# A change to a kernel

A Trainium2 kernel in raw Bass. Each change is traced through the code before it is run; then its result is given, and at the end why.

## The inputs

From the reference program:

~~~python
D_MODEL = 1024
BATCH = 1
SEQ = 256
DEPTH = 2
GRID_W = 64
CTX_LEN = 256
D_FF = 2816
FFN_RES = 0.5
N_MOD = 9
RMS_EPS = 1e-6
NA_HEADS = 8
NA_HEAD_DIM = 64
NA_WIDTH = NA_HEADS * NA_HEAD_DIM
NA_KH = 8
NA_KW = 16
SC_WIDTH = D_MODEL // 2
AB_IN = 3 * NA_WIDTH + 3 * SC_WIDTH
AB_OUT = NA_WIDTH + SC_WIDTH
HY_WIDTH = D_MODEL
HY_EMB = 33
HY_BANDS = (HY_EMB - 1) // 2
HY_FFN = 64
HY_TARGET = 1e-2
HY_FAST_PCT = 0.3
HY_SLOW_PCT = 1.5
N_EVEN = (DEPTH + 1) // 2
N_ODD = DEPTH // 2
kernel_name = 'hybrid_na_shortconv_hyena_dit'
_drawn_inputs = setup_inputs
def setup_inputs(seed: int = 0) -> dict:
    key = jax.random.key(seed)
    ks = jax.random.split(key, 26)
    f32 = jnp.float32
    nrm = lambda k, shape: jax.random.normal(k, shape, f32)
    lin = lambda k, shape, fan_in: nrm(k, shape) * fan_in ** -0.5
    return {
        'x': nrm(ks[0], (BATCH, SEQ, D_MODEL)),
        'c': nrm(ks[1], (BATCH, D_MODEL)),
        'ctx': nrm(ks[2], (BATCH, CTX_LEN, D_MODEL)),
        'c_ctx': nrm(ks[3], (D_MODEL,)),
        'w_mod': 0.5 * lin(ks[4], (DEPTH, D_MODEL, N_MOD * D_MODEL), D_MODEL),
        'b_mod': 0.02 * nrm(ks[5], (DEPTH, N_MOD * D_MODEL)),
        'norm_g': 1.0 + 0.05 * nrm(ks[6], (DEPTH, 6, D_MODEL)),
        'ffn_w_gate': lin(ks[7], (DEPTH, 2, D_MODEL, D_FF), D_MODEL),
        'ffn_w_up': lin(ks[8], (DEPTH, 2, D_MODEL, D_FF), D_MODEL),
        'ffn_w_down': lin(ks[9], (DEPTH, 2, D_FF, D_MODEL), D_FF),
        'ab_w_in': lin(ks[10], (N_EVEN, D_MODEL, AB_IN), D_MODEL),
        'na_rpb': 0.1 * nrm(ks[11], (N_EVEN, NA_HEADS, 2 * NA_KH - 1, 2 * NA_KW - 1)),
        'sc_conv_w': lin(ks[12], (N_EVEN, 3, SC_WIDTH), 3),
        'ab_w_out': lin(ks[13], (N_EVEN, AB_OUT, D_MODEL), AB_OUT),
        'hy_w_in': lin(ks[14], (N_ODD, D_MODEL, 3 * HY_WIDTH), D_MODEL),
        'hy_short_w': lin(ks[15], (N_ODD, 3, 3 * HY_WIDTH), 3),
        'hy_f_w1': lin(ks[16], (N_ODD, HY_EMB, HY_FFN), HY_EMB),
        'hy_f_b1': 0.02 * nrm(ks[17], (N_ODD, HY_FFN)),
        'hy_f_w2': lin(ks[18], (N_ODD, HY_FFN, HY_FFN), HY_FFN),
        'hy_f_b2': 0.02 * nrm(ks[19], (N_ODD, HY_FFN)),
        'hy_f_w3': lin(ks[20], (N_ODD, HY_FFN, HY_FFN), HY_FFN),
        'hy_f_b3': 0.02 * nrm(ks[21], (N_ODD, HY_FFN)),
        'hy_f_w4': lin(ks[22], (N_ODD, HY_FFN, 2 * HY_WIDTH), HY_FFN),
        'hy_sin_freq': 1.0 + 0.1 * nrm(ks[23], (N_ODD, HY_FFN)),
        'hy_bias': 0.5 * nrm(ks[24], (N_ODD, HY_WIDTH)),
        'hy_w_out': lin(ks[25], (N_ODD, HY_WIDTH, D_MODEL), HY_WIDTH),
    }
def setup_inputs(seed=0):
    import zlib
    import numpy as np
    out = dict(_drawn_inputs(seed))
    spreads = {}
    factors = {'na_rpb': 31.813,
     'hy_f_b1': 5.879,
     'hy_f_b2': 5.167,
     'hy_f_b3': 6.319,
     'ctx': 8.0,
     'c_ctx': 5.461}
    for name, (base, spread) in spreads.items():
        noise = np.random.default_rng([zlib.crc32(name.encode()), seed]).standard_normal(out[name].shape)
        drawn = base * np.exp(spread * noise) if base else spread * noise
        out[name] = __import__('jax').numpy.asarray(drawn.astype(out[name].dtype))
    for name, factor in factors.items():
        out[name] = (out[name] * factor).astype(out[name].dtype)
    return out
~~~

## The kernel

This version passes the check below. Parts that the changes do not touch are left out, as marked.

~~~python
import math
from contextlib import ExitStack
import numpy as np
import concourse.bass as bass
from concourse import mybir
F32 = mybir.dt.float32
F32R = mybir.dt.float32r
ACT = mybir.ActivationFunctionType
ALU = mybir.AluOpType
AX = mybir.AxisListType
P = 128
D = 1024
T = 256
KT = D // P
# ... lines 15 to 17 left out
HEADS = 8
DH = 64
GRID_W = 64
# ... lines 21 to 44 left out
LAT, CTX = 0, 1
AHEAD = 4
DUAL_TURNS = 6
# ... lines 48 to 53 left out
JOB_L = [AHEAD, 20, 28, 34]
# ... lines 55 to 67 left out
NORMS = [(PRE, 0, LAT, 0, 0, 1), (PRE, 0, CTX, 0, 0, 1),
# ... lines 69 to 75 left out
NTH = [sum(n[0] == NORMS[q][0] for n in NORMS[:q]) for q in range(len(NORMS))]
HI_ORDER = (2, 0, 1, 3, 6, 4, 5, 7)
# ... lines 78 to 84 left out
S_SHORT = S_CONV + 12
# ... lines 86 to 99 left out
def mod_count(layer, block, stream):
    t = COLS.index((layer, block, 1, stream))
    return t // 2 + 1 if t < BATCH_0[0] else AHEAD + sum(t >= t0 for t0 in BATCH_0[:3])
def is_gate(job):
    return job[1] in GATE_NORM
def job_row(job):
    return next(batch.index(job) for batch in BATCHES if job in batch)
def program(nc, wstream, wmod, cvec_in, bmod, gate_rows, small, x_in, ctx_in, rpb, mask_in, ident_in, turn_in, zfeat, fw1, fw2,
            fw3, fw4, fcols, window_in, dft_in, out):
# ... lines 109 to 114 stand in the diff
            return ctx.enter_context(nc.semaphore(name))
# ... lines 116 to 122 stand in the diff
        cvec = sb("cvec", [P, KT, 2])
        bm = sb("bm", [P, len(COLS) * 4])
        mod = sb("mod", [P, len(COLS) * 4])
        row_sb = sb("row_sb", [WIDE, 512])
        one_in = sb("one_in", [P, 2 * WIDE - 1])
        hot = sb("hot", [P, WIDE], F32R)
        sm = sb("sm", [P, S_COLS])
        coef = sb("coef", [P, len(NORMS), KT])
        pad = sb("pad", [P, 8])
        x_lat = sb("x_lat", [P, 2, D])
        both_hi = sb("h_hi", [P, KT, 2, T], F32R)
        both_lo = sb("h_lo", [P, KT, 2, T], F32R)
# ... lines 135 to 141 stand in the diff
        rstd = sb("rstd", [P, 2 * len(NORMS)])
        diag = sb("diag", [P, 2, P])
        gate_keep = [sb("gate_keep0", [P, D])[:, :], sb("gate_keep1", [P, D])[:, :]]
        ones_mat = sb("ones_mat", [P, P], F32R)
        gated = sb("gated", [P, 2, T])
        act = sb("act", [P, 2, T])
        act_hi = sb("act_hi", [P, 2, T], F32R)
        act_lo = sb("act_lo", [P, 2, T], F32R)
# ... lines 150 to 157 stand in the diff
            v = area[:, at[0]:at[0] + n]
            at[0] += n
            assert at[0] <= 13312
            letters = "abc"[:len(shape)]
            if len(shape) == 1:
                return v
            return v.rearrange(f"p ({' '.join(letters)}) -> p {' '.join(letters)}",
                               **{c: s for c, s in zip(letters, shape)})
        x_ctx = take(2, D)
        act_ctx = take(FT, T)
# ... lines 168 to 175 stand in the diff
        gates = take(3, T)
# ... lines 177 to 182 stand in the diff
        k_s = take(2, D)
        y_f = take(4, D)
# ... lines 185 to 190 stand in the diff
        sin_r = x0[:, 2, :]
        hid = x0[:, 3, :]
        zf = x0[:, 4, :]
        fw = x0[:, 5, :]
# ... lines 195 to 204 left out
        stats = sb("stats", [P, 4, 4])
        acc = ps("acc", [P, 4, 512])
        gu = ps("gu", [P, 2, 512])
        job_p = ps("job_p", [P, 512])
        mean_p = ps("mean_p", [P, 512])
        def region(i):
            return gu[:, i % 2, 0:T]
        def y_tile(t):
            return acc[:, 2 * t:2 * t + 2, :].rearrange("p a b -> p (a b)")
        def columns_of(q, kt):
            bank = [gu[:, 0, :], gu[:, 1, :], mean_p[:, :], gu[:, 0, :]][kt // 2] if q == 3 else acc[:, kt // 2, :]
            return bank[:, (kt % 2) * T:(kt % 2) * T + T]
        def product_b(i):
            return wm[:, 2 * i:2 * i + 2, :]
        def tap_buffer(idx):
            return conv[:, idx % 4, :] if idx < 16 else x0[:, idx - 16, :]
        def inverse_bank(c):
            return [job_p, mean_p][c % 2][:, 0:T]
# ... lines 223 to 231 stand in the diff
        gemv, colsum, mod_ready = sem("gemv_step"), sem("colsum_done"), sem("mod_ready")
        const_in, x_landed, ctx_landed, bias_in = sem("const_in"), sem("x_landed"), sem("ctx_landed"), [sem(f"bias_in{i}") for i in range(4)]
        filt_in, dft_landed = sem("filt_in"), sem("dft_landed")
        made = sem("constants_made")
        c_landed = sem("c_landed")
        alt_landed = [sem("wm_alt_landed0"), sem("wm_alt_landed1")]
        wm_used, row_out, cols_done = sem("wm_used"), sem("row_out"), sem("cols_done")
        total_split, total_done = sem("total_hi_done"), sem("total_lo_done")
        gate_in = [sem(f"gate_in{i}") for i in range(6)]
        gate_free, gate_ready = sem("gate_bank_free"), sem("gate_ready")
        y_done, y_copied, xt_copied = sem("y_done"), sem("y_copied"), sem("xt_copied")
        cs_ready = sem("cs_ready")
        ss_done, root_done, rstd_done = sem("ssum_done"), sem("root_done"), sem("rstd_done")
        coef_done, z_done, x_upd = sem("coef_done"), sem("z_done"), sem("x_updated")
        diag_done, hp_done, zt_done = sem("diag_done"), sem("columns_done"), sem("zt_done")
        hh_done, h_ready = sem("hh_done"), sem("h_ready")
        silu_done, act_mul, act_hi_done, act_lo_done = sem("silu_done"), sem("act_mul"), sem("act_hi_done"), sem("act_lo_done")
        proj_out, conv_step = sem("proj_out"), sem("conv_step")
# ... lines 250 to 256 stand in the diff
        tr_done, un_out, uf_done, yf_step = sem("tr_done"), sem("un_out"), sem("uf_done"), sem("yf_step")
        inv_done, inv_step = sem("inv_done"), sem("inv_step")
        stored = sem("stored")
        X = [x_lat, x_ctx]
        block = ctx.enter_context(nc.Block())
        @block.sync
        def _(sp):
# ... lines 264 to 270 left out
            sp.dma_start(ident[:, :], ident_in).then_inc(const_in, 16)
            sp.dma_start(turn[:, :], turn_in).then_inc(const_in, 16)
# ... lines 273 to 296 left out
        def _(pool):
            def load_job(l, used=None, count=None, dst=wm, sems=wm_landed):
                for part_ in range(4):
                    if used is not None:
                        pool.wait_ge(used, count(part_))
                    src = wmod[l] if isinstance(l, int) else wmod[bass.ds(l, 1)].rearrange("a p k n -> p (a k) n")
                    pool.dma_start(dst[:, 2 * part_:2 * part_ + 2, :],
                                   src[:, 2 * part_:2 * part_ + 2, :]).then_inc(sems[part_ // 2], 16)
            def steps_before(l):
# ... lines 306 to 312 stand in the diff
                    q0 = (r % 2) * GRID_W
                    dst = bias[q0:q0 + GRID_W, h % 4, r // 2, :].rearrange("p (y k) -> p y k", y=ROWS)
                    pool.dma_start(dst, src).then_inc(bias_in[h % 4], 16)
            def mask_bias(h):
                pool.wait_ge(bias_in[h % 4], 64 * (h // 4 + 1))
                v = bias[:, h % 4, :, :].rearrange("p t (y k) -> p (t y) k", y=ROWS)
                nc.gpsimd.tensor_tensor(v, v, mask[:, :].unsqueeze(1).to_broadcast([P, 2 * ROWS, GRID_W]),
                                        ALU.add).then_inc(masked, 1)
            def load_gate(layer, block_, streams=(LAT,)):
                g = GATE_OF[layer, block_]
                for s in streams:
                    pool.dma_start(gate_tile[layer, block_, s],
                                   bass.AP(gate_rows.tensor, gate_rows.offset + 2 * D * g, [[0, P], [1, D]])).then_inc(gate_in[g], 16)
            def load_gain(layer, block_):
                g = GATE_OF[layer, block_]
                pool.dma_start(z_tok[:, GATE_SLOT[g], :],
                               bass.AP(gate_rows.tensor, gate_rows.offset + 2 * D * g + D, [[0, P], [1, D]])).then_inc(gate_in[g], 16)
            load_job(0)
            load_job(1, dst=wm_alt, sems=alt_landed)
            load_job(2, wm_used, lambda part_: 1 + part_ // 2)
            load_job(3, wm_used, lambda part_: 3 + part_ // 2, wm_alt, alt_landed)
            load_job(AHEAD, wm_used, lambda part_: 5 + part_ // 2)
            load_gate(0, 2, (LAT, CTX))
            pool.wait_ge(h_ready, 16)
            load_gain(0, 2)
            with pool.Fori(1, DUAL_TURNS) as i:
                load_job(i + AHEAD, gemv, lambda part_: i * 16 + (2 * part_ - 6))
            pool.wait_ge(gate_ready, 4)
# ... lines 341 to 347 stand in the diff
            for h in range(4):
                load_bias(h)
            for h in range(4):
                mask_bias(h)
# ... lines 352 to 357 stand in the diff
            pool.dma_start(fw[0:HY_FFN, 64:128], fw2).then_inc(filt_in, 16)
            pool.dma_start(fw[0:HY_FFN, 128:192], fw3).then_inc(filt_in, 16)
            pool.dma_start(fc[0:HY_FFN, :], fcols).then_inc(filt_in, 16)
            pool.dma_start(dft, dft_in).then_inc(dft_landed, 16)
# ... lines 362 to 366 left out
            with pool.Fori(JOB_L[1] + 1, JOB_L[2] + 1) as l:
# ... lines 368 to 373 left out
            pool.wait_ge(inv_done, KT)
# ... lines 375 to 380 left out
        def _(a):
            def split_hi(u, phase, first=False):
                turn = u * 16 if isinstance(u, int) else None
                if isinstance(u, int):
                    a.wait_ge(landed[u % RAW], 16 * (u // RAW + 1))
                else:
                    base, i = u.base, u.i
                    a.wait_ge(landed[base % RAW], i * 32 + 16 * (base // RAW + 1))
                if not first:
                    a.wait_ge(pe_done, at_unit(u, -RING + 1))
                nc.scalar.activation(whi[:, phase % RING, :], raw[:, phase % RAW, :], ACT.Copy).then_inc(hi_done, 1)
# ... lines 392 to 401 left out
            def square(q, t):
# ... lines 403 to 407 left out
                elif kind == POST:
                    if t == 0:
                        a.wait_ge(y_done, NTH[q] + 1)
                    else:
                        a.wait_ge(pe_done, Y_END[NTH[q]])
# ... lines 413 to 415 left out
                else:
                    a.wait_ge(x_upd, 2 * NTH[q - 1] + t + 1)
# ... lines 418 to 420 left out
                nc.scalar.activation(root[:, i:i + 1], ssum[:, i:i + 1], ACT.Sqrt, bias=eps[:, 0:1],
                                     scale=1.0 / D).then_inc(root_done, 1)
            def h_his(q, kts=HI_ORDER):
                p = NTH[q]
                _, layer, stream, _, shift, _ = NORMS[q]
                for kt in kts:
                    col = mod_column(layer, shift, stream, kt)
                    if q == 0 or kt // 2 % 2 == 0:
                        a.wait_ge(zt_done, scaled(q, kt))
                        nc.scalar.activation(h_hi[stream][:, kt, :], z[:, kt, :], ACT.Copy).then_inc(hh_done, 1)
                        continue
                    a.wait_ge(coef_done, p + 1)
                    a.wait_ge(mod_ready, mod_count(layer, shift, stream))
                    if q == 1 and kt == kts[0]:
                        a.wait_ge(h_ready, KT)
                    a.wait_ge(hp_done, 4 * p + kt // 2 + 1)
                    nc.scalar.activation(z[:, kt, :], columns_of(q, kt), ACT.Identity, bias=mod[:, col:col + 1],
                                         scale=coef[:, p, kt:kt + 1])
                    nc.scalar.activation(h_hi[stream][:, kt, :], columns_of(q, kt), ACT.Identity, bias=mod[:, col:col + 1],
                                         scale=coef[:, p, kt:kt + 1]).then_inc(hh_done, 1)
# ... lines 441 to 451 left out
            def job_hi(j):
# ... lines 453 to 455 left out
                nc.scalar.activation(total_hi[:, :], part[:, :], ACT.Copy).then_inc(total_split, 1)
            def gate_silu(n, s):
                nc.scalar.activation(gated[:, s, :], gu[:, s, 0:T], ACT.Silu).then_inc(silu_done, 1)
            def act_his(n, s):
                a.wait_ge(act_mul, n + 1)
                nc.scalar.activation(act_hi[:, s, :], act[:, s, :], ACT.Copy).then_inc(act_hi_done, 1)
# ... lines 462 to 474 left out
            def context_his(ft, s, u):
# ... lines 476 to 478 left out
                nc.scalar.activation(act_hi[:, s, :], src, ACT.Copy).then_inc(act_hi_done, 1)
            def copy_y(t):
# ... lines 481 to 484 left out
                nc.scalar.activation(z_tok[:, t, :], y_tile(t), ACT.Copy).then_inc(y_copied, 1)
            def both_turn(u, n, ft, t, last=False):
                for k in range(6):
# ... lines 488 to 499 left out
                    if k in (1, 3):
                        a.wait_ge(act_mul, 2 * s + n + 1)
                        nc.scalar.activation(act_hi[:, s, :], act[:, s, :], ACT.Copy).then_inc(act_hi_done, 1)
# ... lines 503 to 516 left out
            def row(l):
# ... lines 518 to 520 left out
                nc.scalar.activation(row_sb[0:2, :], [job_p, gu[:, 0, :]][l % 2][0:2, :], ACT.Copy).then_inc(row_out, 1)
            def batch_rows(b):
                last = [job for jobs in JOBS for job in jobs].index(BATCHES[b][-1])
                a.wait_ge(colsum, last + 1)
                a.wait_ge(cols_done, AHEAD + b)
                nc.scalar.activation(row_sb[:, :], job_p[0:WIDE, :], ACT.Copy).then_inc(row_out, 1)
# ... lines 527 to 552 left out
            beside = {0: lambda: square(2, 0), 1: lambda: (square(2, 1), batch_rows(0)), 5: lambda: square(3, 0),
                      6: lambda: square(3, 1), 9: lambda: h_his(3, (0, 1)), 10: lambda: h_his(3, (2, 3)),
                      11: lambda: h_his(3, (4, 5)), 13: lambda: h_his(3, (6, 7))}
            for ft in range(FT):
                if ft + 2 < FT:
                    context_his(ft + 2, ft % 2, Unit(U_CD + ft + 2))
                split(Unit(U_CD + ft + RING))
                if ft in beside:
                    beside[ft]()
# ... lines 562 to 578 stand in the diff
                if idx in beside:
                    beside[idx]()
            def exps(h):
                for t in range(2):
# ... lines 583 to 586 left out
                    nc.scalar.activation(prob[:, i % 4, :], scores(i), ACT.Exp, bias=stats[:, i % 4, 1:2],
                                         accum_out=stats[:, i % 4, 2:3]).then_inc(p_exp, 1)
# ... lines 589 to 596 left out
            for t in range(4):
                nc.scalar.activation(v_n[:, t, :], acc[:, t, :], ACT.Copy).then_inc(proj_out, 1)
            for h in range(HEADS):
                for t in range(2):
                    i = 2 * h + t
                    a.wait_ge(pt_done, i + 1)
                    if h >= 2:
                        a.wait_ge(pv_done, h - 1)
                    nc.scalar.activation(prob_t[h % 2][:, :, t * P:(t + 1) * P],
                                         acc[:, t, :].rearrange("p (k q) -> p k q", k=4),
# ... lines 607 to 612 stand in the diff
                        nc.scalar.activation(m_hi[:, 4 + c, :], conv_b[:, c, :], ACT.Copy).then_inc(m_half, 1)
            for c in range(6):
                split(Unit(U_ABO + c + RING))
            load_table(ACT.Sqrt)
# ... lines 617 to 646 left out
            def mixed_hi(c):
                a.wait_ge(inv_step, 2 * c + 2)
                nc.scalar.activation(m_hi[:, c, :], conv[:, c % 4, :], ACT.Copy).then_inc(m_half, 1)
            for idx in range(24):
# ... lines 651 to 654 left out
                nc.scalar.activation(tap_buffer(idx), region(idx), ACT.Copy,
                                     scale=sm[:, S_SHORT + 24 + j:S_SHORT + 25 + j]).then_inc(hy_act, 1)
# ... lines 657 to 659 left out
                if idx in (TR_AT[0] + 1, TR_AT[1] + 1):
                    g = (TR_AT[0] + 1, TR_AT[1] + 1).index(idx)
                    a.wait_ge(tr_done, g + 1)
                    nc.scalar.activation(u_n[:, 0, g * 512:g * 512 + 512], job_p[:, :], ACT.Copy).then_inc(un_out, 1)
                    nc.scalar.activation(u_n[:, 1, g * 512:g * 512 + 512], mean_p[:, :], ACT.Copy).then_inc(un_out, 1)
# ... lines 665 to 678 left out
        def _(v):
            def split(u):
# ... lines 681 to 683 left out
                nc.vector.tensor_tensor(wlo[:, u.base % RING, :], raw[:, u.base % RAW, :],
                                        whi[:, u.base % RING, :].bitcast(F32), ALU.subtract).then_inc(lo_done, 1)
# ... lines 686 to 701 left out
            def job_lo(j, row_):
# ... lines 703 to 706 left out
                nc.vector.tensor_tensor(total_lo[:, :], part[:, :], total_hi[:, :].bitcast(F32),
                                        ALU.subtract).then_inc(total_done, 1)
            def gate_out(j, job):
# ... lines 710 to 714 left out
                nc.vector.tensor_tensor(tile, mean_p[:, :], tile, ALU.add).then_inc(gate_free, 1)
                v.wait_ge(gate_free, n + 1)
                nc.vector.scalar_tensor_tensor(out=tile, in0=tile, scalar=GATE_RES[block_],
                                               in1=z_tok[:, GATE_SLOT[g], half * 512:half * 512 + 512],
                                               op0=ALU.mult, op1=ALU.mult).then_inc(gate_ready, 1)
# ... lines 720 to 747 left out
            def scale(q, t, cols=slice(0, D)):
# ... lines 749 to 778 left out
            def h_los(q, kts=None):
                if kts is not None:
                    for kt in kts:
                        if kt // 2 % 2 == 0:
                            scale_columns(q, kt)
                    for kt in kts:
                        h_lo_of(q, kt)
                    return
                scale_columns(q, 0)
                scale_columns(q, 1)
                h_lo_of(q, 0)
                h_lo_of(q, 1)
                h_lo_of(q, 2)
                scale_columns(q, 4)
                h_lo_of(q, 3)
                scale_columns(q, 5)
                for kt in range(4, KT):
                    h_lo_of(q, kt)
# ... lines 797 to 868 left out
            def context_los(ft, s):
                v.wait_ge(act_hi_done, ft + (FT + 1))
                src = act_ctx[:, ft, :] if isinstance(ft, int) else act_ctx[:, bass.ds(ft, 1), :].rearrange("p a b -> p (a b)")
                nc.vector.tensor_tensor(act_lo[:, s, :], src, act_hi[:, s, :].bitcast(F32),
                                        ALU.subtract).then_inc(act_lo_done, 1)
            def both_turn(u, n, ft, i, dual):
# ... lines 875 to 891 left out
                for k in range(6):
# ... lines 893 to 896 left out
                    if k in (1, 3):
                        v.wait_ge(silu_done, ft + (s + 1))
                        v.wait_ge(pe_done, at_unit(u, k + 1))
                        nc.vector.tensor_tensor(act[:, s, :], gated[:, 0, :], gu[:, 1, 0:T], ALU.mult).then_inc(act_mul, 1)
                        dst = act_ctx[:, ft + s, :] if isinstance(ft, int) \
                            else act_ctx[:, bass.ds(ft + s, 1), :].rearrange("p a b -> p (a b)")
                        nc.vector.tensor_tensor(dst, gated[:, 1, :], gu[:, 1, T:2 * T], ALU.mult).then_inc(act_mul, 1)
# ... lines 904 to 927 left out
            for b in range(4):
                v.wait_ge(hp_done, b + 1)
                nc.vector.tensor_copy(z[:, 2 * b:2 * b + 2, :].rearrange("p a b -> p (a b)"), acc[:, b, :]).then_inc(xt_copied, 1)
# ... lines 931 to 935 left out
            norm_coef(0)
            norm_coef(1)
            first_los()
            split(Unit(RAW))
# ... lines 940 to 945 stand in the diff
                if end is None:
                    both_turn(Unit(6 * i), 4 * i, 2 * i, i, i < DUAL_TURNS)
                else:
                    with v.Fori(i, end) as j:
                        both_turn(Unit(0, j), j * 4, j * 2, j, i < DUAL_TURNS)
            def token_post(q, t):
                reciprocal(q, t)
                scale(q, t)
# ... lines 954 to 963 left out
            def short_conv(c):
                n = 5 * c
                v.wait_ge(proj_out, 4 + 3 * c + 3)
                nc.vector.tensor_tensor(prod[:, 0, :], gates[:, 0, :], gates[:, 1, :], ALU.mult).then_inc(conv_step, 1)
                v.wait_ge(conv_step, n + 1)
                w = [sm[:, S_CONV + 4 * i + c:S_CONV + 4 * i + c + 1] for i in range(3)]
                nc.vector.tensor_scalar(conv_b[:, c, :], prod[:, 0, :], w[1], None, ALU.mult).then_inc(conv_step, 1)
                v.wait_ge(conv_step, n + 2)
                nc.vector.scalar_tensor_tensor(out=conv_b[:, c, 1:T], in0=prod[:, 0, 0:T - 1], scalar=w[0],
                                               in1=conv_b[:, c, 1:T], op0=ALU.mult, op1=ALU.add).then_inc(conv_step, 1)
                v.wait_ge(conv_step, n + 3)
                nc.vector.scalar_tensor_tensor(out=conv_b[:, c, 0:T - 1], in0=prod[:, 0, 1:T], scalar=w[2],
                                               in1=conv_b[:, c, 0:T - 1], op0=ALU.mult, op1=ALU.add).then_inc(conv_step, 1)
                v.wait_ge(conv_step, n + 4)
                nc.vector.tensor_tensor(conv_b[:, c, :], conv_b[:, c, :], gates[:, 2, :], ALU.mult).then_inc(conv_step, 1)
            def maxima(h):
                for t in range(2):
                    i, n = 2 * h + t, soft_of(2 * h + t)
                    v.wait_ge(s_done, i + 1)
                    if i >= 4:
                        v.wait_ge(p_norm, i - 3)
                    nc.vector.tensor_reduce(stats[:, i % 4, 0:1], scores(i), AX.X, ALU.max).then_inc(soft_step, 1)
                    v.wait_ge(soft_step, n + 1)
                    nc.vector.tensor_scalar(stats[:, i % 4, 1:2], stats[:, i % 4, 0:1], -1.0, None, ALU.mult).then_inc(s_max, 1)
# ... lines 988 to 995 stand in the diff
            def pair_out(pair):
                v.wait_ge(pv_done, 2 * pair + 2)
                o = pair_bank(pair)[:, 0:T]
                nc.vector.tensor_copy(m_hi[:, pair, :], o).then_inc(m_half, 1)
                v.wait_ge(m_half, 4 + pair + 1)
                nc.vector.tensor_tensor(m_lo[:, pair, :], o, m_hi[:, pair, :].bitcast(F32),
                                        ALU.subtract).then_inc(m_ready, 1)
            def normalise(h):
                for t in range(2):
                    i = 2 * h + t
# ... lines 1006 to 1017 stand in the diff
                if idx in beside:
# ... lines 1019 to 1031 stand in the diff
                        nc.vector.tensor_tensor(m_lo[:, 4 + c, :], conv_b[:, c, :], m_hi[:, 4 + c, :].bitcast(F32),
                                                ALU.subtract).then_inc(m_ready, 1)
                if h % 2 == 0 and h >= 4:
                    pair_out(h // 2 - 2)
            pair_out(HEADS // 2 - 2)
            pair_out(HEADS // 2 - 1)
# ... lines 1038 to 1089 left out
            def taps(idx):
# ... lines 1091 to 1096 left out
                nc.vector.scalar_tensor_tensor(out=c[:, 1:T], in0=r[:, 0:T - 1], scalar=w0, in1=c[:, 1:T],
                                               op0=ALU.mult, op1=ALU.add).then_inc(hy_step, 1)
                v.wait_ge(hy_step, n + 1)
                nc.vector.scalar_tensor_tensor(out=c[:, 0:T - 1], in0=r[:, 1:T], scalar=w2, in1=c[:, 0:T - 1],
                                               op0=ALU.mult, op1=ALU.add).then_inc(hy_step, 1)
                v.wait_ge(hy_step, n + 2)
                if idx < 16 and idx % 2:
                    nc.vector.tensor_tensor(u_t[:, idx // 2, :], conv[:, (idx - 1) % 4, :], c, ALU.mult).then_inc(hy_step, 1)
            def inverse_out(c):
# ... lines 1106 to 1109 left out
                nc.vector.scalar_tensor_tensor(out=conv[:, c % 4, :], in0=u_t[:, c, :], scalar=b, in1=inverse_bank(c),
                                               op0=ALU.mult, op1=ALU.add).then_inc(inv_step, 1)
                v.wait_ge(inv_step, 2 * c + 1)
                nc.vector.tensor_tensor(conv[:, c % 4, :], conv[:, c % 4, :], x0[:, c, :], ALU.mult).then_inc(inv_step, 1)
                v.wait_ge(m_half, 8 + c + 1)
                nc.vector.tensor_tensor(m_lo[:, c, :], conv[:, c % 4, :], m_hi[:, c, :].bitcast(F32),
                                        ALU.subtract).then_inc(m_ready, 1)
            def spectrum_product(g, step_):
# ... lines 1118 to 1121 left out
                if step_ == 4:
                    v.wait_ge(yf_step, YF_STEPS * g + 4)
                    nc.vector.tensor_tensor(product_b(1)[0:1, 0, :], acc[0:1, 2, :], k_nyq[g][0:1, :], ALU.mult).then_inc(yf_step, 1)
                    return
                if step_ in (5, 6):
                    v.wait_ge(yf_step, YF_STEPS * g + (5 if step_ == 6 else 3))
                    dst = (re, s_)[step_ - 5]
                    nc.vector.tensor_tensor(dst, dst, product_b(step_ - 5), (ALU.subtract, ALU.add)[step_ - 5]).then_inc(yf_step, 1)
# ... lines 1130 to 1132 left out
                nc.vector.tensor_tensor(dst, acc[:, banks, :], k_[:, :, cols], ALU.mult).then_inc(yf_step, 1)
# ... lines 1134 to 1158 left out
        def _(pe):
# ... lines 1160 to 1175 left out
            def job_sum(j, job=None, first=False):
# ... lines 1177 to 1184 left out
                nc.tensor.matmul(job_p[0:WIDE, :], hot[:, :], total_hi[:, :], start=first, stop=False,
                                 skip_group_check=True)
                nc.tensor.matmul(job_p[0:WIDE, :], hot[:, :], total_lo[:, :], start=False, stop=True,
                                 skip_group_check=True).then_inc(colsum, 1)
# ... lines 1189 to 1205 left out
            def token_product(t, kt_first, kt_last, x_hi, x_lo, s):
                tok = slice(t * P, t * P + P)
# ... lines 1208 to 1274 left out
            def ahead(l):
                src, sems = ((wm, wm_landed), (wm_alt, alt_landed))[l % 2]
# ... lines 1277 to 1350 left out
            pe.wait_ge(mod_ready, AHEAD)
# ... lines 1352 to 1374 left out
            def keep_warm(n):
                for _ in range(n):
                    nc.tensor.matmul(gu[:, 1, 0:P], ident[:, :], ident[:, :], start=True, stop=True)
            lat = (h_hi[LAT], h_lo[LAT])
            pe.wait_ge(h_ready, 8 * 3)
            pe.wait_ge(act_mul, 2 * FT)
# ... lines 1381 to 1386 stand in the diff
                    norm_columns(5, 1)
            con = (h_hi[CTX], h_lo[CTX])
# ... lines 1389 to 1410 stand in the diff
                pe.wait_ge(lo_done, u.base + 1)
                for half in range(2):
                    kt = 2 * c + half
                    w_hi, w_lo = (w[:, s, half * 512:half * 512 + 512] for w in (whi, wlo))
                    for t in range(4):
                        st = t // 2
                        tok = slice((t % 2) * P, (t % 2) * P + P)
                        x_hi, x_lo = h_hi[st][:, kt, tok], h_lo[st][:, kt, tok]
                        nc.tensor.matmul(acc[:, t, :], x_hi, w_hi, start=(kt == 0), stop=False, skip_group_check=True)
                        nc.tensor.matmul(acc[:, t, :], x_lo, w_hi, start=False, stop=False, skip_group_check=True)
# ... lines 1421 to 1426 stand in the diff
                    pe.wait_ge(proj_out, 24)
                pe.wait_ge(pt_out, 2 * h + 2)
                pair = h // 2
# ... lines 1430 to 1436 stand in the diff
                                           prob_t[h % 2][:, k, :], start=(k == 0), stop=(k == 3))
                ins.then_inc(pv_done, 1)
            for h in range(HEADS):
                for t in range(2):
                    i = 2 * h + t
                    pe.wait_ge(p_norm, i + 1)
# ... lines 1443 to 1452 stand in the diff
            def projected(u, kt, first, last, ready, spectra=None):
                pe.wait_ge(lo_done, u.base + 1)
                pe.wait_ge(m_ready, ready)
                for t in range(2):
                    if spectra is not None:
                        pe.wait_ge(yf_step, spectra[t])
                    ins = token_product(t, first, last, m_hi[:, kt, :], m_lo[:, kt, :], u.base % RING)
# ... lines 1460 to 1473 left out
            def filter_layer(l):
# ... lines 1475 to 1481 left out
                nc.tensor.matmul(mean_p[H, 0:T], w, x_, start=True, stop=True).then_inc(fp, 1)
            def filter_out(i):
                th, half = i % 2, i // 2
                if i == 0:
                    pe.wait_ge(fa, 3)
                    pe.wait_ge(mod_ready, AHEAD + 3)
# ... lines 1488 to 1493 left out
            def spectrum(i):
# ... lines 1495 to 1498 left out
                for th in range(2):
                    if what == "nyquist":
                        out_, w_, x_ = spectrum_bank(i)[0:1, :], dft[:, 2 + th, 0:1], p_f
                    else:
                        base = 0 if what == "re" else 2
# ... lines 1504 to 1525 left out
            def u_spectrum(g, b):
# ... lines 1527 to 1530 left out
                base = 0 if b < 2 else 2
# ... lines 1532 to 1568 left out
    def __init__(self, base, i=None):
        self.base, self.i = base, i
# ... lines 1571 to 1607 left out
def rows(w):
# ... lines 1609 to 1640 left out
def constants():
# ... lines 1642 to 1663 left out
    turn = np.kron(np.eye(2, dtype=f), np.eye(GRID_W, dtype=f)[::-1])
# ... lines 1665 to 1684 left out
~~~

## The check

Each version is built for the chip and then run in the instruction-level simulator with its race detector on. The run must end, and the outputs must be finite and agree with the reference within bounds. A version can fail by a data race, a semaphore race, a deadlock, NaN or inf, wrong values, a read of memory that it has not written, or a refusal by the build. The simulator fills memory that was never written with NaN and refuses most reads of bytes that still belong to an earlier tile.

## Change 1, to the kernel above

~~~diff
--- before.py
+++ after.py
@@ -109,6 +109,10 @@
     with ExitStack() as ctx:
         def sb(name, shape, dt=F32):
             return ctx.enter_context(nc.sbuf_tensor(name, shape, dt))
+        def both(name, shape):
+            with nc.sbuf_tensor(name, shape, F32) as plain:
+                pass
+            return plain, sb(name + "_r", shape, F32R)
         def ps(name, shape):
             return ctx.enter_context(nc.psum_tensor(name, shape, F32))
         def sem(name):
@@ -116,7 +120,7 @@
         raw = sb("raw", [P, RAW, UNIT])
         whi = sb("whi", [P, RING, UNIT], F32R)
         wlo = sb("wlo", [P, RING, UNIT], F32R)
-        wm = sb("wm", [P, 8, 512])
+        wm, wm_r = both("wm", [P, 8, 512])
         part = sb("part", [P, 512])
         total_hi = sb("total_hi", [P, 512], F32R)
         total_lo = sb("total_lo", [P, 512], F32R)
@@ -135,7 +139,7 @@
         h_hi = [both_hi[:, :, s, :] for s in (LAT, CTX)]
         h_lo = [both_lo[:, :, s, :] for s in (LAT, CTX)]
         m_hi, m_lo = h_hi[CTX], h_lo[CTX]
-        z = sb("z", [P, KT, T])
+        z, z_r = both("z", [P, KT, T])
         z_tok = z[:, :, :].rearrange("p (t a) b -> p t (a b)", t=2)
         ssum = sb("ssum", [P, 2 * len(NORMS)])
         root = sb("root", [P, 2 * len(NORMS)])
@@ -150,8 +154,9 @@
         eps = sb("eps", [P, 1])
         ident = sb("ident", [P, P])
         turn = sb("turn", [P, P])
+        turn_r = sb("turn_r", [P, P], F32R)
         mask = sb("mask", [P, GRID_W])
-        area = sb("area", [P, 13312])
+        area, area_r = both("area", [P, 13312])
         at = [0]
         def take(*shape):
             n = int(np.prod(shape))
@@ -168,8 +173,9 @@
         wm_alt = act_ctx[:, 0:16, :].rearrange("p a b -> p (a b)").rearrange("p (k n) -> p k n", n=512)
         at[0] = KT * T
         bias = take(4, 2, T)
-        q_t = take(4, T)
-        k_t = take(4, 2 * T)
+        q_at = at[0]
+        take(4, T)
+        take(4, 2 * T)
         v_n = take(4, 512)
         conv_b = take(4, T)
         prob = take(4, 2 * T)
@@ -177,6 +183,7 @@
         prod = take(1, T)
         at[0] -= 4 * T
         prob_t = [take(4, T), x_ctx[:, 0, :].rearrange("p (a b) -> p a b", a=4)]
+        prob_diag = act[:, :, :].rearrange("p s (i q) -> p (s i) q", q=P)
         gate_2 = [prob[:, 0:2, :].rearrange("p a b -> p (a b)"), prob[:, 2:4, :].rearrange("p a b -> p (a b)")]
         at[0] = 0
         k_re = take(2, D)
@@ -185,6 +192,10 @@
         dft = take(8, T)
         x0 = take(KT, T)
         conv = take(4, T)
+        q_both = area_r[:, q_at:q_at + 2 * D].rearrange("p (h q) -> p h q", h=HEADS)
+        k_both = wm_r
+        k_lo = z_r[:, :, :].rearrange("p (j a) b -> p j (a b)", a=2)
+        bias_slots = [area_r[:, o:o + D].rearrange("p (s t k) -> p s t k", s=2, t=2) for o in (q_at + 2 * D, D)]
         k_nyq = [part, row_sb]
         sin_a = x0[:, 0, :]
         sin_k = x0[:, 1, :]
@@ -223,9 +234,21 @@
         def spectrum_bank(i):
             return [gu[:, 0, :], gu[:, 1, :], job_p[:, :]][i] if i < 3 else [mean_p[:, :], job_p[:, :]][(i - 3) % 2]
         def scores(i):
-            return [gu[:, 0, :], gu[:, 1, :], job_p[:, :], mean_p[:, :]][i % 4]
+            return [job_p[:, :], mean_p[:, :], gu[:, 0, :], gu[:, 1, :]][i % 4]
         def pair_bank(pair):
-            return acc[:, 2 + pair % 2, :] if pair < 3 else gu[:, 0, :]
+            return acc[:, 2 + pair % 2, :] if pair < 3 else job_p[:, :]
+        def head_rows(h):
+            return slice(DH * (h % 2), DH * (h % 2) + DH)
+        def other_rows(h):
+            return head_rows(h + 1)
+        def bias_part(h, part_):
+            if h < 2:
+                return bias_slots[h][:, part_, :, :]
+            if h == 2:
+                return (act_hi, act_lo)[part_][:, :, :]
+            if h == 3:
+                return (total_hi, total_lo)[part_][:, :].rearrange("p (t k) -> p t k", t=2)
+            return (both_hi, both_lo)[part_][:, 2 * h - 8:2 * h - 6, LAT, :]
         landed = [sem(f"unit_landed{i}") for i in range(RAW)]
         hi_done, lo_done, pe_done = sem("hi_done"), sem("lo_done"), sem("pe_done")
         wm_landed = [sem("wm_landed0"), sem("wm_landed1")]
@@ -250,7 +273,8 @@
         s_done, s_max, p_exp, p_norm = sem("s_done"), sem("s_max"), sem("p_exp"), sem("p_norm")
         soft_step = sem("soft_step")
         pt_done, pt_out, pv_done = sem("pt_done"), sem("pt_out"), sem("pv_done")
-        masked = sem("masked")
+        masked, bias_hi, bias_ready, turn_made = sem("masked"), sem("bias_hi"), sem("bias_ready"), sem("turn_made")
+        qk_lo, k_copied = sem("qk_lo"), sem("k_copied")
         m_half, m_ready = sem("m_hi_done"), sem("m_ready")
         hy_act, hy_step, u_ready = sem("hy_act"), sem("hy_step"), sem("u_ready")
         fp, fa, fd = sem("filter_pe"), sem("filter_act"), sem("filter_dve")
@@ -306,7 +330,7 @@
                 return lambda part_: l * 8 + (10 + 2 * part_)
             def load_bias(h):
                 if h >= 4:
-                    pool.wait_ge(p_exp, 2 * (h - 4) + 2)
+                    pool.wait_ge(bias_ready, h - 3)
                 for r in range(ROWS):
                     src = bass.AP(rpb.tensor, rpb.offset + (h * 15 + 7 - r) * 127,
                                   [[1, GRID_W], [127, ROWS], [1, GRID_W]])
@@ -341,7 +365,7 @@
             for b in (5, 8):
                 load_gate(0, b)
                 load_gain(0, b)
-            with pool.Fori(AHEAD + DUAL_TURNS, JOB_L[1] + 1) as l:
+            with pool.Fori(AHEAD + DUAL_TURNS, JOB_L[1]) as l:
                 load_job(l, gemv, steps_before(l))
             pool.wait_ge(const_in, 16 * 5)
             pool.wait_ge(pe_done, U_AB)
@@ -352,6 +376,8 @@
             for h in range(4, HEADS):
                 load_bias(h)
                 mask_bias(h)
+            pool.wait_ge(s_done, 2 * HEADS)
+            load_job(JOB_L[1])
             pool.wait_ge(x_upd, 2 * 3)
             pool.dma_start(zf[0:HY_EMB, :], zfeat).then_inc(filt_in, 16)
             pool.dma_start(fw[0:HY_EMB, 0:64], fw1).then_inc(filt_in, 16)
@@ -562,17 +588,30 @@
             def take_out(idx):
                 a.wait_ge(pe_done, U_AB + idx + 1)
                 if idx < 4:
-                    ins = nc.scalar.activation(q_t[:, idx, :], region(idx), ACT.Copy, scale=DH ** -0.5)
+                    for h in (2 * idx, 2 * idx + 1):
+                        ins = nc.scalar.activation(q_both[head_rows(h), h, :], region(idx)[head_rows(h), :], ACT.Copy,
+                                                   scale=DH ** -0.5)
                 elif idx < 16:
                     if idx >= 7:
                         a.wait_ge(conv_step, 5 * ((idx - 4) // 3))
                     ins = nc.scalar.activation(gates[:, (idx - 4) % 3, :], region(idx), ACT.Copy)
                 else:
-                    ins = nc.scalar.activation(k_t[:, idx - 16, :], gu[:, idx % 2, :], ACT.Copy)
+                    for h in (2 * idx - 32, 2 * idx - 31):
+                        ins = nc.scalar.activation(k_both[head_rows(h), h, :], gu[head_rows(h), idx % 2, :], ACT.Copy)
                 ins.then_inc(proj_out, 1)
+                if idx >= 16:
+                    a.wait_ge(proj_out, idx + 1)
+                    for h in (2 * idx - 32, 2 * idx - 31):
+                        nc.scalar.activation(k_both[other_rows(h), h, :], k_both[head_rows(h), h, :].bitcast(F32),
+                                             ACT.Copy).then_inc(k_copied, 1)
+            def bias_his(h):
+                if h == 1:
+                    a.wait_ge(hp_done, 4 * NTH[5] + 4)
+                a.wait_ge(masked, h + 1)
+                nc.scalar.activation(bias_part(h, 0), bias[:, h % 4, :, :], ACT.Copy).then_inc(bias_hi, 1)
             beside = {0: lambda: square(4, 0), 1: lambda: square(4, 1), 4: lambda: square(5, 0), 5: lambda: square(5, 1),
                       8: lambda: h_his(5, (0, 1)), 9: lambda: h_his(5, (2, 3)), 10: lambda: h_his(5, (4, 5)),
-                      11: lambda: h_his(5, (6, 7))}
+                      11: lambda: h_his(5, (6, 7)), **{12 + h: lambda h=h: bias_his(h) for h in range(4)}}
             for idx in range(20):
                 take_out(idx)
                 split(Unit(U_AB + idx + RING))
@@ -607,6 +646,8 @@
                                          ACT.Copy).then_inc(pt_out, 1)
                 if h + 2 < HEADS:
                     exps(h + 2)
+                if h < 4:
+                    bias_his(4 + h)
                 if h == 0:
                     for c in range(4):
                         a.wait_ge(conv_step, 5 * (c + 1))
@@ -940,6 +981,7 @@
             h_los(1)
             for u in range(RAW + 1, RING):
                 split(Unit(u))
+            nc.vector.tensor_copy(turn_r[:, :], turn[:, :]).then_inc(turn_made, 1)
             v.wait_ge(made, 4)
             v.wait_ge(cs_ready, 1)
             for i, end in turns_of(0):
@@ -988,8 +1030,7 @@
             def soft_of(i):
                 return soft_base[i]
             soft_base, recip_base, n = {}, {}, 0
-            for base, h in [(soft_base, 0), (soft_base, 1), (recip_base, 0), (recip_base, 1)] \
-                    + [(base, h) for h in range(2, HEADS) for base in (soft_base, recip_base)]:
+            for base, h in [(soft_base, 0), (soft_base, 1)]                     + [x for h in range(HEADS) for x in ((recip_base, h), (soft_base, h + 2)) if x[1] < HEADS]:
                 for t in range(2):
                     base[2 * h + t] = n
                     n += 1
@@ -1006,12 +1047,32 @@
                     v.wait_ge(p_exp, i + 1)
                     nc.vector.reciprocal(stats[:, i % 4, 3:4], stats[:, i % 4, 2:3]).then_inc(soft_step, 1)
                     v.wait_ge(soft_step, recip_base[i] + 1)
-                    nc.vector.tensor_scalar(prob[:, i % 4, :], prob[:, i % 4, :], stats[:, i % 4, 3:4], None,
+                    nc.vector.tensor_scalar(prob_diag[:, i % 4, :], ident[:, :], stats[:, i % 4, 3:4], None,
                                             ALU.mult).then_inc(p_norm, 1)
+            def q_los(j):
+                v.wait_ge(proj_out, j + 1)
+                for h in (2 * j, 2 * j + 1):
+                    nc.vector.scalar_tensor_tensor(out=q_both[other_rows(h), h, :], in0=region(j)[head_rows(h), :],
+                                                   scalar=DH ** -0.5, in1=q_both[head_rows(h), h, :].bitcast(F32),
+                                                   op0=ALU.mult, op1=ALU.subtract).then_inc(qk_lo, 1)
+            def k_los(j):
+                v.wait_ge(proj_out, 16 + j + 1)
+                for h in (2 * j, 2 * j + 1):
+                    nc.vector.tensor_tensor(k_lo[head_rows(h), j, :], gu[head_rows(h), j % 2, :],
+                                            k_both[head_rows(h), h, :].bitcast(F32), ALU.subtract).then_inc(qk_lo, 1)
+            def bias_los(h):
+                v.wait_ge(bias_hi, h + 1)
+                nc.vector.tensor_tensor(bias_part(h, 1), bias[:, h % 4, :, :], bias_part(h, 0).bitcast(F32),
+                                        ALU.subtract).then_inc(bias_ready, 1)
             beside = {1: lambda: token_post(4, 0), 2: lambda: (add(4, 0), token_post(4, 1)), 3: lambda: add(4, 1),
                       5: lambda: spread(5, 0), 6: lambda: spread(5, 1), 8: lambda: h_los(5, (0, 1)),
-                      9: lambda: h_los(5, (2, 3)), 10: lambda: h_los(5, (4, 5)), 11: lambda: h_los(5, (6, 7))}
+                      9: lambda: h_los(5, (2, 3)), 10: lambda: h_los(5, (4, 5)), 11: lambda: h_los(5, (6, 7)),
+                      **{13 + h: lambda h=h: bias_los(h) for h in range(4)}}
             for idx in range(24):
+                if idx < 4:
+                    q_los(idx)
+                if 16 <= idx < 20:
+                    k_los(idx - 16)
                 if idx >= 6 and idx % 3 == 0 and idx <= 15:
                     short_conv(idx // 3 - 2)
                 split(Unit(U_AB + idx + RING))
@@ -1019,13 +1080,19 @@
                     beside[idx]()
                 if idx == 20:
                     maxima(0)
+                if idx == 21:
                     maxima(1)
-                if idx == 21:
                     normalise(0)
+                if idx == 23:
+                    maxima(2)
                     normalise(1)
+                    maxima(3)
             for h in range(2, HEADS):
-                maxima(h)
                 normalise(h)
+                if h < 6:
+                    bias_los(h + 2)
+                if h + 2 < HEADS:
+                    maxima(h + 2)
                 if h == 2:
                     for c in range(4):
                         v.wait_ge(m_half, c + 1)
@@ -1381,6 +1448,8 @@
             for idx in range(16):
                 if idx >= 2:
                     pe.wait_ge(proj_out, idx - 1)
+                if 2 <= idx < 6:
+                    pe.wait_ge(qk_lo, 2 * (idx - 1))
                 column_unit(Unit(U_AB + idx), region(idx), lat)
                 if idx == 7:
                     norm_columns(5, 0)
@@ -1389,22 +1458,30 @@
             pe.wait_ge(h_ready, 8 * 4)
             for idx in range(16, 20):
                 pe.wait_ge(proj_out, idx - 1)
+                if idx >= 18:
+                    pe.wait_ge(qk_lo, 8 + 2 * (idx - 17))
                 column_unit(Unit(U_AB + idx), gu[:, idx % 2, :], (both_hi, both_lo))
             def score(h):
-                rows = slice(DH * (h % 2), DH * (h % 2) + DH)
-                pe.wait_ge(masked, h + 1)
+                rows = head_rows(h)
+                pe.wait_ge(bias_ready, h + 1)
+                if h < 2:
+                    pe.wait_ge(k_copied, (2, 8)[h])
+                    pe.wait_ge(qk_lo, (10, 16)[h])
                 for t in range(2):
                     i = 2 * h + t
                     if h >= 2:
                         pe.wait_ge(p_exp, i - 3)
-                    nc.tensor.matmul(scores(i), q_t[rows, h // 2, t * P:(t + 1) * P], k_t[rows, h // 2, :],
-                                     start=True, stop=False, skip_group_check=True)
-                    nc.tensor.matmul(scores(i)[:, 0:T], turn[:, :], bias[:, h % 4, t, :], start=False, stop=True,
+                    tok = slice(t * P, t * P + P)
+                    nc.tensor.matmul(scores(i), q_both[:, h, tok], k_both[:, h, :], start=True, stop=False, skip_group_check=True)
+                    nc.tensor.matmul(scores(i), q_both[rows, h, tok], k_lo[rows, h // 2, :], start=False, stop=False,
+                                     skip_group_check=True)
+                    nc.tensor.matmul(scores(i)[:, 0:T], turn_r[:, :], bias_part(h, 0)[:, t, :], start=False, stop=False,
+                                     skip_group_check=True)
+                    nc.tensor.matmul(scores(i)[:, 0:T], turn_r[:, :], bias_part(h, 1)[:, t, :], start=False, stop=True,
                                      skip_group_check=True).then_inc(s_done, 1)
-            pe.wait_ge(proj_out, 20)
+            pe.wait_ge(turn_made, 1)
             pe.wait_ge(mod_ready, AHEAD + 1)
             score(0)
-            score(1)
             for c in range(4):
                 u = Unit(U_AB + 20 + c)
                 s = u.base % RING
@@ -1421,6 +1498,9 @@
                         ins = nc.tensor.matmul(acc[:, t, :], x_hi, w_lo, start=False, stop=(kt == KT - 1),
                                                skip_group_check=True)
                 ins.then_inc(pe_done, 1)
+                if c == 0:
+                    score(1)
+            score(2)
             pe.wait_ge(proj_out, 22)
             def values(h):
                 if h == 0:
@@ -1430,7 +1510,7 @@
                 if h == 4:
                     pe.wait_ge(m_ready, 4 + 1)
                 if h == 6:
-                    pe.wait_ge(p_exp, 14)
+                    pe.wait_ge(p_exp, 13)
                 rows = slice(DH * (h % 2), DH * (h % 2) + DH)
                 for k in range(4):
                     ins = nc.tensor.matmul(pair_bank(pair)[rows, 0:T], v_n[:, k, h * DH:(h + 1) * DH],
@@ -1443,10 +1523,11 @@
                     if h:
                         pe.wait_ge(pt_out, i - 1)
                     for k in range(4):
-                        ins = nc.tensor.transpose(acc[:, t, k * P:(k + 1) * P], prob[:, i % 4, k * P:(k + 1) * P], ident[:, :])
+                        ins = nc.tensor.matmul(acc[:, t, k * P:(k + 1) * P], prob[:, i % 4, k * P:(k + 1) * P],
+                                               prob_diag[:, i % 4, :], start=True, stop=True)
                     ins.then_inc(pt_done, 1)
-                if h + 2 < HEADS:
-                    score(h + 2)
+                if h + 3 < HEADS:
+                    score(h + 3)
                 if h:
                     values(h - 1)
             values(HEADS - 1)
~~~

### Trace

1. The hunks in order.
   - `both` gives `wm`, `z` and `area` an F32R twin. `turn_r` is new, 512 bytes per partition.
   - `q_t` and `k_t` become `q_both` (area), `k_both` (`wm_r`) and `k_lo` (`z_r`). `prob_diag` lies on `act`, and `bias_slots` lie in area.
   - `scores` rotates its banks; pair 3 moves to `job_p`. `bias_part` adds act, total and LAT h buffers.
   - New semaphores: `bias_hi`, `bias_ready`, `turn_made`, `qk_lo`, `k_copied`.
   - Pool: `load_bias` waits on `bias_ready`; job 20 is loaded after `s_done` 16.
   - ScalarE: `take_out`, `bias_his`. VectorE: `turn_r` copy, `q_los`, `k_los`, `bias_los`, new softmax order.
   - TensorE: extra waits, four matmuls per score, score(h+3), diagonal matmul in place of the transpose, `p_exp` 13.

2. Twin allocation. The plain tensor is allocated and released, and the same-sized F32R tensor follows at once, so it takes the same bytes. Old contents are a hazard of ordering, taken up below. Growth is 512 bytes, and the total cannot be formed from the printed lines.

3. Area offsets. `at[0]` is 2048, bias takes 2048, so `q_at` = 4096. `q_both` is 4096..6143. Slot 0 is 6144..7167, the rest of the two takes (1024 + 2048). `v_n` still starts at 7168. Slot 1 is 1024..2047, which is `x_ctx[:, 1, :]`; `prob_t[1]` is 0..1023. No overlap among live buffers.

4. Is `x_ctx` still needed when `bias_his(1)` writes slot 1? It waits `hp_done, 4 * NTH[5] + 4`, the last of the column groups that TensorE makes for norm 5. The squares of norm 5 ran on ScalarE at idx 4 and 5. Closed.

5. Who writes q? ScalarE writes `q_both[head_rows(h), h, :]`, VectorE the other half after `proj_out` j+1. TensorE overwrites gu bank 0 at idx 2 after `qk_lo` 2, and at idx 5 waits 8, which is `q_los(3)`. The act_ctx bytes beneath were consumed before `pe_done` U_AB+1, on which `take_out` waits. The output starts on the other 64 partitions, while in0 (PSUM) and in1 (SBUF) start together. The Trainium skill's VectorE page judges the output's start quadrant apart from the inputs', so it may start elsewhere; two SBUF inputs in different quadrants do not occur.

6. Who writes k? At idx 16 heads 0 and 1; a wait on `proj_out` 17 precedes the copy to the other rows. `k_los(0)` gives `qk_lo` 10, which idx 18 awaits before gu bank 0 is reused; idx 19 awaits 12. score(0) needs `k_copied` 2 and `qk_lo` 10; score(1) needs 8 and 16, all of k, and also frees gu 0 and gu 1 for i = 2, 3. From score(1) on, the removed `proj_out` 20 wait is covered, since `k_los(3)` itself waits on 20. The product over 128 rows is (q_hi + q_lo)k_hi, and the 64-row one adds q_hi k_lo.

7. Is `wm` still in use by job 19? `batch_rows(0)` on ScalarE waits `colsum` for the batch's last job, long before idx 16, so its sums are finished. `Fori(10, 20)` no longer loads 20; `load_job(JOB_L[1])` waits `s_done` 16, after every read of `k_both`. Consumers of job 20 are left out; none is printed in the attention stretch, and jobs 21 onward load only after `x_upd` 6.

8. `z` under `k_lo`: VectorE's `h_los(5)` ends at idx 11 and waited on ScalarE's `hh_done` writes; `k_los` writes at idx 16 after its wait on `proj_out` 17, which ScalarE gives after the `pe_done` of a unit that TensorE issues behind its wait on `h_ready` 32. Closed.

9. Bias. Head 0: `masked` 1, `bias_hi` 1 at ScalarE idx 12, `bias_ready` 1 at VectorE idx 13. Head 3 at idx 15 and 16 uses total_hi and total_lo, already consumed by `colsum`. Head 4 writes LAT kt 0, 1: ScalarE does it after copying `acc` to `v_n` and after `pt_done` 2, which follows the V products that read LAT. Pool reloads slot 0 after `bias_ready` 1, when both readers are done; `mask_bias(4)` waits 128 on `bias_in[0]`.

10. Soft numbering. The list gives s0, s1, r0, s2, r1, s3, r2, s4. The code runs maxima 0; maxima 1, normalise 0; maxima 2, normalise 1, maxima 3; then normalise(h), maxima(h+2). The bases match: s0 is 0,1, s1 is 2,3, r0 is 4,5, s2 is 6,7.

11. Deadlock by hand. maxima(1) needs score(1), issued after V unit c = 0. score(2) follows c = 3 and needs `p_exp` 1 and 2. maxima(3) needs score(3), issued in the loop at h = 0 after `p_norm` 1, 2, with `p_exp` 3, 4. In the middle, maxima(4) needs score(4) with `bias_ready` 5; `bias_los(4)` stands before it and waits on `bias_his(4)`, after exps(2), itself after `pt_done` 2. At the last, score(7) at h = 4 needs `p_norm` 10, `p_exp` 12 and `bias_ready` 8, all from VectorE h ≤ 5 before maxima(7). The places of exps(0) and exps(1) are left out (589 to 596); they need only maxima 0 and 1, which precede normalise(0). No cycle appears.

12. `prob_diag` slot reuse: normalise(i) waits `p_exp` i+1; ScalarE issues that exp in a turn after `pt_done` for i−4, so TensorE has finished with the slot. The matmul of prob by the diagonal gives transposed, scaled columns.

13. Pair 3 on `job_p`: the last score there is i = 12, so `p_exp` 13 is the exact count. `pair_out(3)` waits `pv_done` 8. Bank reuse in score waits `p_exp` i−3, which follows VectorE's maximum as well. The PSUM page's bank × quadrant conflict is avoided by these waits.

14. `turn_r`: does VectorE know that `turn` has landed? Its own const_in wait is left out. Earlier it waits `hp_done`, produced by TensorE work on x; the DMA of `turn` directly follows that of `ident` on the same semaphore, and pool's full count is 80. The printed lines do not show the wait, nor do they show its absence.

15. Weighing: no certain fault. The riskiest new access is `k_both` in `wm`, closed by `colsum` before and `pool.wait_ge(s_done, 2 * HEADS)` after. What remains open is the `turn` copy's unseen wait. The forecast is a pass, with a data race as the chief alternative.

Verdict before the run: it passes the check (chance of passing: 75 in 100).

### Result

The version passed the check.

## Why change 1 passed

A near version deadlocked:

~~~text
DeadlockException: Deadlock detected!
simulate(): machine quiescent with 5 timeline(s) still parked — deadlock:
  Core 0: DVE waits for PE, PE waits for DVE.
  The program has branches, so an instruction said to be still to come may never run.
  Core 0: DVE is stuck at I-3741 (EventSemaphore, just before kernel.py:1027): s_done (Sem158) is 8 and must be >= 9. PE I-7813 (Matmult, kernel.py:1480) would add 1, but comes 4 instructions after I-7809, where PE is stuck; 7 more instructions would add to it.
[cut]
~~~

From that version to this one:

~~~diff
--- before.py
+++ after.py
@@ -1090,8 +1090,8 @@
             for h in range(2, HEADS):
                 normalise(h)
+                if h < 6:
+                    bias_los(h + 2)
                 if h + 2 < HEADS:
                     maxima(h + 2)
-                if h < 6:
-                    bias_los(h + 2)
                 if h == 2:
                     for c in range(4):
~~~

The riskiest point is VectorE's order inside `for h in range(2, HEADS)`. At h = 2 `maxima(4)` waits `s_done` 9, which score(4) supplies. On TensorE score(4) begins with `pe.wait_ge(bias_ready, h + 1)`, that is 5, and the fifth `bias_ready` comes only from `bias_los(4)`, also on VectorE. The passing version issues `bias_los(h + 2)` before `maxima(h + 2)`. Its own wait, `bias_hi` 5, is met by ScalarE's `bias_his(4)` after exps(2), for which `normalise(2)` has already waited; `bias_his(4)` also waits `masked` 5, and Pool's reload for that needs only `bias_ready` 1.

The near version has the two in the other order. Its message shows VectorE stuck with `s_done` at 8 and needing 9: heads 0 to 3 are scored, and `maxima(4)` is waiting. The missing increment is I-7813, four instructions past I-7809, where TensorE is stuck. The message does not say what I-7809 waits on; the code leaves `bias_ready` 5. Of the two waits that score(4) has before the matmuls of its first tile, the other, `p_exp` 5, was already met, since `normalise(2)`, which stands before `maxima(4)` on VectorE, waits `p_exp` 6. "DVE waits for PE, PE waits for DVE" names that circle. `bias_los(4)` stood behind the blocked wait.

The rule comes from the code: an engine's stream stops at an unmet wait, so an increment placed after that wait cannot help to meet it.

The trace in hindsight. The forecast was right. Step 11 decided it: it says `bias_los(4)` "stands before" `maxima(4)` and follows its wait back to exps(2), the very order that the near version breaks.

One phrase there is false: for score(7), "`p_norm` 10, `p_exp` 12 and `bias_ready` 8, all from VectorE". The `p_exp` increments come from ScalarE's Exp activation; only the other two are VectorE's.

Step 7 rests on left-out lines for job 20's consumers and for the last job of batch 0; step 14 for VectorE's wait on `turn`; step 11 for the places of exps(0) and exps(1). The pass settles these doubts for the simulator only; no chip run is shown.

To carry over. When a change puts a new producer on an engine that also waits for its consumer's result, check in each loop trip that the producer stands before that wait in the engine's stream, and that its own waits do not lead back to it.
